# A change to a kernel

A Trainium2 kernel in raw Bass. Each change is traced through the code before it is run; then its result is given, and at the end why.

## The inputs

From the reference program:

~~~python
D_MODEL = 2048
BATCH = 1
SEQ = 256
DEPTH = 2
HEAD_DIM = 64
A_Q_HEADS = D_MODEL // (2 * HEAD_DIM)
A_KV_HEADS = 2
A_WINDOW = 128
B_HEADS = D_MODEL // (2 * HEAD_DIM)
C_HEADS = D_MODEL // HEAD_DIM
C_PAIRS = ((128, 1), (512, 4), (2048, 16))
BLOCK = 128
D_FF = ((8 * D_MODEL // 3 + 255) // 256) * 256
N_EVEN = (DEPTH + 1) // 2
N_ODD = DEPTH // 2
EVEN_IN = (A_Q_HEADS + 2 * A_KV_HEADS + 3 * B_HEADS) * HEAD_DIM
EVEN_OUT = (A_Q_HEADS + B_HEADS) * HEAD_DIM
ODD_IN = 3 * C_HEADS * HEAD_DIM
ODD_OUT = C_HEADS * HEAD_DIM
RMS_EPS = 1e-6
kernel_name = 'hybrid_swa_sink_stickbreak_dilated'
_drawn_inputs = setup_inputs
def setup_inputs(seed: int = 0) -> dict:
    key = jax.random.key(seed)
    ks = jax.random.split(key, 15)
    def normal(k, shape, scale):
        return jax.random.normal(k, shape, jnp.float32) * scale
    out_scale = (2.0 * DEPTH) ** -0.5
    return {
        'x': normal(ks[0], (BATCH, SEQ, D_MODEL), 1.0),
        'attn_norm': 1.0 + normal(ks[1], (DEPTH, D_MODEL), 0.1),
        'ffn_norm': 1.0 + normal(ks[2], (DEPTH, D_MODEL), 0.1),
        'even_w_in': normal(ks[3], (N_EVEN, D_MODEL, EVEN_IN), D_MODEL ** -0.5),
        'even_q_norm': 1.0 + normal(ks[4], (N_EVEN, HEAD_DIM), 0.1),
        'even_k_norm': 1.0 + normal(ks[5], (N_EVEN, HEAD_DIM), 0.1),
        'even_sinks': normal(ks[6], (N_EVEN, A_Q_HEADS), 0.5),
        'even_w_out': normal(ks[7], (N_EVEN, EVEN_OUT, D_MODEL), EVEN_OUT ** -0.5 * out_scale),
        'odd_w_in': normal(ks[8], (N_ODD, D_MODEL, ODD_IN), D_MODEL ** -0.5),
        'odd_q_norm': 1.0 + normal(ks[9], (N_ODD, HEAD_DIM), 0.1),
        'odd_k_norm': 1.0 + normal(ks[10], (N_ODD, HEAD_DIM), 0.1),
        'odd_w_out': normal(ks[11], (N_ODD, ODD_OUT, D_MODEL), ODD_OUT ** -0.5 * out_scale),
        'ffn_w_gate': normal(ks[12], (DEPTH, D_MODEL, D_FF), D_MODEL ** -0.5),
        'ffn_w_up': normal(ks[13], (DEPTH, D_MODEL, D_FF), D_MODEL ** -0.5),
        'ffn_w_down': normal(ks[14], (DEPTH, D_FF, D_MODEL), D_FF ** -0.5 * out_scale),
    }
def setup_inputs(seed=0):
    import zlib
    import numpy as np
    out = dict(_drawn_inputs(seed))
    spreads = {}
    factors = {'even_q_norm': 6.21,
     'even_k_norm': 5.646,
     'even_sinks': 23.683,
     'odd_q_norm': 4.162,
     'odd_k_norm': 4.096}
    for name, (base, spread) in spreads.items():
        noise = np.random.default_rng([zlib.crc32(name.encode()), seed]).standard_normal(out[name].shape)
        drawn = base * np.exp(spread * noise) if base else spread * noise
        out[name] = __import__('jax').numpy.asarray(drawn.astype(out[name].dtype))
    for name, factor in factors.items():
        out[name] = (out[name] * factor).astype(out[name].dtype)
    return out
~~~

## The kernel

This version passes the check below. Parts that the changes do not touch are left out, as marked.

~~~python
from contextlib import ExitStack, contextmanager
import numpy as np
import concourse.bass as bass
from concourse import mybir
F32 = mybir.dt.float32
F32R = mybir.dt.float32r
U16 = mybir.dt.uint16
ALU = mybir.AluOpType
ACT = mybir.ActivationFunctionType
AX_X = mybir.AxisListType.X
P = 128
HD = 64
GROUP = 8
NB = 512
CHUNK = 4 * NB
HALF = CHUNK // 2
RAW = 4
SPLIT = 4
AHEAD = 3
EPS = 1e-6
NEG = -1e30
S384 = 3 * P
PAIRS = GROUP // 2
VISITS_A = ((4, (), (0, 1)), (12, (0,), (2, 3)), (20, (1, 2), (4, 5)), (28, (3, 4), (6, 7)), (36, (5, 6), ()), (38, (7,), ()))
CHAINS_A = ((4, 9), (8, 13), (12, 17), (16, 21), (20, 25), (24, 29), (28, 33), (31, 36))
VISITS_B = ((40, 44, 47, 51, 54, 58, 62, 66, 70, 73, 76), (0, 1, 2, 3, None, 4, 5, 6, 7), 2)
TURN_A = (7, 9, 11, 13, 15, 17, 19, 20)
class Count:
    def __init__(self):
        self.c, self.per, self.i = 0, 0, None
    def past(self, n):
        return self.i is not None or self.c >= n
    def value(self, more=0, unit=1):
        at = (self.c + more) * unit
        return at if self.i is None else self.i * (self.per * unit) + at
    def slot(self, ring, more=0):
        assert self.per % ring == 0
        return (self.c + more) % ring
    def turn(self, ring, more=0, plus=0, unit=1):
        at = ((self.c + more) // ring + plus) * unit
        return at if self.i is None else self.i * (self.per // ring * unit) + at
# ... lines 42 to 46 left out
        self.xT = Count()
# ... lines 48 to 51 left out
        self.pair = Count()
        self.hT = Count()
        self.kt = Count()
        self.sets = [Count(), Count()]
    @contextmanager
    def loop(self, eng, rounds, sets=(0, 0), **per):
        known = {"half": self.half, "chunk": self.chunk, "norm": self.norm, "qkT": self.qkT, "pair": self.pair,
                 "hT": self.hT, "kt": self.kt}
        every = [(v, per.get(k, 0)) for k, v in known.items()] + list(zip(self.sets, sets))
        start = [v.c for v, _ in every]
        with eng.Fori(0, rounds) as i:
            for v, k in every:
                v.i, v.per = (i, k) if k else (None, 0)
            yield i
            for (v, k), c in zip(every, start):
                assert v.c == c + k, (v.c, c, k)
                v.i, v.c, v.per = None, c + rounds * k, 0
# ... lines 69 to 81 left out
def visit_steps(pv, qk, scored):
    gone = min(pv, default=0)
    return ([("pv", j, gone, scored) for j in pv] + [("qk", j, gone, scored) for j in qk]
            + [(what, j, gone, scored) for j in pv for what in ("hi", "lo")])
def chain_steps(j, t, at, merge):
    return [(what, j, 0, 0) for what, k in (("score", at), ("scale", at + 1), ("words", at + 2),
                                            ("merge low", merge), ("merge high", merge + 1)) if k == t]
def steps_a(t):
    out, scored = [], 0
    for v, pv, qk in VISITS_A:
        scored += len(qk)
        if v == t:
            out += visit_steps(pv, qk, scored)
    for j, (at, merge) in enumerate(CHAINS_A):
        out += chain_steps(j, t, at, merge)
    return out
# ... lines 98 to 132 left out
def decoder_kernel(nc, widths, x_in, attn_norm, ffn_norm, even_w_in, even_q_norm, even_k_norm, even_sinks,
                   even_w_out, odd_w_in, odd_q_norm, odd_k_norm, odd_w_out, w_gate, w_up, w_down,
                   consts, bias_in, out):
    _, SEQ, D = x_in.shape
    FF = w_gate.shape[2]
    MT = SEQ // P
    KT = D // P
    JB = D // NB
    FB = FF // NB
    FK = FF // P
    NA = even_sinks.shape[1]
    NC = D // HD
    CG = NC // GROUP
    assert MT == 2 and KT == 16 and JB == 4 and NA == 2 * GROUP and FF % NB == 0
    AQ, AK = NA * HD, 2 * HD
    OFF, at = {}, 0
# ... lines 149 to 151 left out
    BIG = ("b_keep", "b_mask", "tri", "ones")
    CONSTS = len(widths) - 1 - len(BIG) + 8 + 1
    HALVES = 4 + 8 * 8 + 2 * 4 * 8 + 3 * CG * 8 + 2 * (2 * FB * 8 + FK * 2)
    BQ = AQ + 2 * AK
    with ExitStack() as ctx:
        def sb(name, shape, dt, stack=ctx):
            return stack.enter_context(nc.sbuf_tensor(name, shape, dt))
        def sem(name):
            return ctx.enter_context(nc.semaphore(name))
# ... lines 161 to 163 left out
        w_lo = sb("w_lo", [P, SPLIT, HALF], F32R)
        xT_hi = sb("xT_hi", [P, KT, SEQ], F32R)
        xT_lo = sb("xT_lo", [P, KT, SEQ], F32R)
        x = sb("x", [P, MT, D], F32)
        with ExitStack() as s1:
            stage_hi = sb("stage_hi", [P, 4, SEQ], F32R, s1)
            stage_lo = sb("stage_lo", [P, 4, SEQ], F32R, s1)
            hT = sb("hT", [P, FK, SEQ], F32, s1)
            silu_g = sb("silu_g", [P, MT, NB], F32, s1)
            hid = sb("hid", [P, MT, NB], F32, s1)
            words = sb("words", [P, 2, MT, NB], U16, s1)
            wordsT = sb("wordsT", [P, 2, 4, SEQ], U16, s1)
        oT_hi = sb("oT_hi", [P, KT, SEQ], F32R)
        oT_lo = sb("oT_lo", [P, KT, SEQ], F32R)
        q_nat = sb("q_nat", [P, MT, NB], F32)
        k_nat = sb("k_nat", [P, MT, NB], F32)
        v_nat = sb("v_nat", [P, MT, NB], F32)
        qT = sb("qT", [P, 4, SEQ], F32)
        kT = sb("kT", [P, 4, SEQ], F32)
        sq = sb("sq", [P, MT, NB], F32)
        n_words = sq[:, :, :].rearrange("p m n -> p (m n)").bitcast(U16).rearrange("p (w m n) -> p w m n", w=2, m=MT)
# ... lines 185 to 197 left out
        ident = c["ident"]
        gains = sb("gains", [P, 2 * 2 * KT], F32)
        qk_gain = sb("qk_gain", [P, 4], F32)
        sinks = sb("sinks", [P, NA], F32)
        sumsq = sb("sumsq", [P, MT, JB], F32)
        msq = sb("msq", [P, MT], F32)
        rstd = sb("rstd", [P, MT], F32)
        hsum = sb("hsum", [P, MT * GROUP], F32)
        hrstd = sb("hrstd", [P, MT * GROUP], F32)
        smax = sb("smax", [P, 2, 2], F32)
        nmax = sb("nmax", [P, 2, 2], F32)
        den = sb("den", [P, 2, 2], F32)
        sink_e = sb("sink_e", [P, 2, 2], F32)
        rden = sb("rden", [P, 2, 2], F32)
        acc = [ctx.enter_context(nc.psum_tensor(f"acc{i}", [P, NB], F32)) for i in range(4)]
        work_all = ctx.enter_context(nc.psum_tensor("work", [P, 4, NB], F32))
        work = [work_all[:, i, :] for i in range(4)]
        down_bank = [work[0:2], acc[0:2], work[2:4], acc[2:4]]
        raw_loaded = [sem(f"raw_loaded{i}") for i in range(RAW)]
        first_loaded = sem("first_loaded")
        third_loaded = sem("third_loaded")
        zeros_made = sem("zeros_made")
        const_loaded = sem("const_loaded")
        big_loaded = sem("big_loaded")
        x_loaded = [sem(f"x_loaded{j}") for j in range(JB)]
        gain_loaded = sem("gain_loaded")
        bias_loaded = [sem(f"bias_loaded{i}") for i in range(2)]
        hi_ready = sem("hi_ready")
        lo_ready = sem("lo_ready")
        half_used = sem("half_used")
        acc_free = [sem(f"acc_free{i}") for i in range(2)]
        gainT_done = sem("gainT_done")
        gains_ready = sem("gains_ready")
        x_ready = sem("x_ready")
        xT_done = sem("xT_done")
        xhi_ready = sem("xhi_ready")
        xT_ready = sem("xT_ready")
        first_hi = sem("first_hi")
        first_lo = sem("first_lo")
        sumsq_ready = sem("sumsq_ready")
        msq_ready = sem("msq_ready")
        rstd_ready = sem("rstd_ready")
        hsum_ready = sem("hsum_ready")
        hrstd_ready = sem("hrstd_ready")
        normed = sem("normed")
        qkT_done = sem("qkT_done")
        qkT_ready = sem("qkT_ready")
        s_done = sem("s_done")
        s_ready = sem("s_ready")
        p_made = sem("p_made")
        mid_done = sem("mid_done")
        pt_ready = sem("pt_ready")
        pt_merged = sem("pt_merged")
        log_ready = sem("log_ready")
        mid_ready = sem("mid_ready")
        tri_made = sem("tri_made")
        thi_ready = sem("thi_ready")
        tlo_ready = sem("tlo_ready")
        o_done = sem("o_done")
        ohi_ready = sem("ohi_ready")
        oT_ready = sem("oT_ready")
        words_ready = sem("words_ready")
        p_split = sem("p_split")
        n_split = sem("n_split")
        n_turned = sem("n_turned")
        n_merged = sem("n_merged")
        n_ready = sem("n_ready")
        p_turned = [sem(f"p_turned{i}") for i in range(2)]
        wordsT_loaded = sem("wordsT_loaded")
        hT_ready = sem("hT_ready")
        shi_ready = sem("shi_ready")
# ... lines 269 to 281 left out
        stored = sem("stored")
        def xT_banks(j, pair):
            return (work[0:2], work[2:4], acc[0:2])[j % 2 if pair is None else pair]
        def heads_view(t):
            return t.rearrange("p m (h d) -> p (m h) d", d=HD)
        k_dup = k_nat[:, 0, :].rearrange("p (m n) -> p m n", m=MT)
        def score_banks(j):
            b0 = 2 * (j % 2)
            return work_all[:, b0:b0 + 2, 0:S384]
        def out_banks(j):
            b0 = 2 * (j % 2)
            return work_all[:, b0:b0 + 2, S384:NB]
        def cut(t):
            return t.rearrange("p h (b k) -> p h b k", k=P)[:, :, 0:3:2, :]
        def for_cut(t):
            return t[:, :].unsqueeze(1).unsqueeze(1).broadcast_to([P, 2, 2, P])
        def load_x(eng, j):
            eng.dma_start(x[:, :, j * NB:(j + 1) * NB],
                          x_in[0].rearrange("(m p) n -> p m n", p=P)[:, :, j * NB:(j + 1) * NB]
                          ).then_inc(x_loaded[j], 16)
        def taken_out(eng, n):
            for free, taken in zip(acc_free, n.sets):
                if taken.past(1):
                    eng.wait_ge(free, taken.value())
        TURNS_B = ((19, (29, 32), 35, q_nat, qT, NA // 2), (32, (38, 39), None, k_nat, kT, NA // 2),
                   (41, (53, 54), 55, q_nat, qT, NA // 2 + PAIRS), (49, (56, 57), None, k_nat, kT, NA // 2 + PAIRS))
        def walk(eng, e):
# ... lines 309 to 311 left out
            def half(**what):
                e.half(**what)
                n.half.c += 1
            def evacuate(dst, acc_set, pairs=0):
                e.evacuate(dst, acc_set, pairs)
                n.sets[acc_set].c += 1
            def xT(gain, j, needs=None, pair=None):
                e.xT(gain, j, needs, pair)
                n.xT.c += 1
            def norm_b(t):
                e.norm_b(t)
                n.norm.c += 1
            def qkT(src, dst, gain, gone=0):
                e.qkT(src, dst, gain, gone)
                n.qkT.c += 1
            def attend(slots, k, kind, kt0, layer_c=None, kv=None):
                steps = steps_a(k) if kind == "soft" else [step + (0,) for step in steps_at(slots, k)]
                for what, j, gone, scored in steps:
                    e.attend(what, j, gone, kind, kt0, layer_c, kv, scored)
                if k == slots[0][-1] + 1:
                    n.pair.c += sum(v is not None for v in slots[1])
            def nat_words(src, plain=False):
                e.nat_words(src, plain)
                n.turn.c += 1
# ... lines 336 to 356 left out
            def needed(x0, k):
                return (first_lo, 1) if x0 + k == 0 else (xT_ready, x0 + k // 2 + 1)
            def block(acc_set, src=(xT_hi, xT_lo), extra=None, first=False, added=None):
                x0 = n.xT.c // JB * JB if n.xT.c % JB else n.xT.c - JB
                for k in range(8):
                    half(src=src, kts=(2 * k, 2 * k + 1), acc_set=acc_set, start=k == 0, stop=k == 7,
                         needs=needed(x0, k) if first else None, added=added)
                    if extra:
                        extra(k)
            def residual(banks):
                e.residual(banks)
                n.x.c += 1
            def down_residual(j, behind=0):
                e.down_residual(j, behind)
                n.x.c += 1
            def rms(step):
                if 0 <= step < JB:
                    e.squares(step)
                if step == JB:
                    e.rms()
                    n.rms.c += 1
            def stick(t):
                attend(VISITS_B, t, "stick", NA // 2)
                for i, (words, merges, scale, src, dst, scored) in enumerate(TURNS_B):
                    if t in merges:
                        (e.nat_merge if dst is qT else e.key_merge)(dst, merges.index(t), i + 2, scored)
                    if t == scale:
                        e.nat_scale(HD ** -0.5, i + 2)
                    if t == words:
                        nat_words(src, True)
            def out_projection(gain, kind):
                src = (oT_hi, oT_lo)
                p0 = n.pair.c // (KT) * KT
# ... lines 390 to 414 left out
            def feed_forward(layer):
                x0 = n.x.c
                def with_gate(k):
                    if k == 1:
                        xT(2 + layer, 3, x0)
                    rms(k - 2)
# ... lines 421 to 426 left out
                def hidden(j, k):
                    if k == 1:
                        e.hidden_words()
                    if k == 3:
                        e.hidden_turn()
                    if k == 7:
                        e.hidden(j)
                        n.hT.c += 1
                def ff_block(j, extra=None):
                    block(0, extra=lambda k: hidden(j, k))
                    e.gate(0)
                    n.sets[0].c += 1
                    block(1, extra=extra)
                    e.up(1)
                    n.sets[1].c += 1
                def stage(kt, slot):
                    e.stage(kt, slot)
                    n.kt.c += 1
# ... lines 445 to 447 left out
                def rows(at, tiles=4, start=False):
                    for t in range(tiles):
                        half(down=0, stage=t, start=start and t == 0)
                        if start:
                            hidden(FB - 1, 2 * t)
                        stage(at + t + 1, (t + 1) % 4)
                        half(down=1, stage=t, start=start and t == 0)
                        if start:
                            hidden(FB - 1, 2 * t + 1)
# ... lines 457 to 484 left out
            def with_a_queries(k):
                if k in (1, 3):
                    xT(0, 2 + k // 2)
                rms(k - 3)
# ... lines 489 to 537 left out
            def with_queries(k):
                if k == 0:
                    down_residual(3, 1)
                if k == 1:
                    xT(1, 2, x0, pair=1)
                if k == 3:
                    xT(1, 3, x0 + 1, pair=0)
                rms(k - 2)
# ... lines 546 to 559 left out
        def nothing(*args, **named):
            return None
# ... lines 562 to 580 left out
        def _(sp):
            n = Counts()
            def chunk(src, tiles=None):
                if n.chunk.past(RAW):
                    sp.wait_ge(lo_ready, n.chunk.value(1 - RAW, unit=2))
                s = n.chunk.slot(RAW)
                dst = raw[:, s, :]
                if tiles:
                    dst = dst.rearrange("p (t n) -> p t n", t=tiles)
                sp.dma_start(dst, src).then_inc(raw_loaded[s], 16)
                n.chunk.c += 1
            def columns(w, cols, which=range(KT // 4), after=None):
                wv = w.rearrange("(c t p) n -> c p t n", t=4, p=P)
                for k in which:
                    chunk(wv[k][:, :, cols], 4)
                    if after and k in after:
                        after[k]()
            turned, turned_nat = Count(), Count()
            def turn_nat():
                turned_nat.c += 1
                sp.wait_ge(n_split, turned_nat.c)
                if turned_nat.c > 1:
                    sp.wait_ge(n_merged, 2 * (turned_nat.c - 1))
                sp.dma_start_transpose(n_wordsT[:, :, :, :, :].rearrange("p w m t q -> p (w m t) q"),
                                       n_words.rearrange("p w m n -> p (w m n)")).then_inc(n_turned, 16)
            def turn_weights():
                turned.c += 1
                b = (turned.c - 1) % 2
                sp.wait_ge(p_split, turned.c)
                if turned.c > 2:
                    sp.wait_ge(pt_merged, 2 * (turned.c - 2))
                sp.dma_start_transpose(p_wordsT[:, b, :, :, :].rearrange("p w h (k q) -> p (w h k) q", q=P),
                                       p_words[:, b, :, :, :].rearrange("p w h k -> p (w h k)")
                                       ).then_inc(p_turned[b], 16)
                if turned.c + 2 <= bias_in.shape[0]:
                    load_bias(turned.c + 1)
            def load_bias(s):
                if s >= 2:
                    sp.wait_ge(max_made, s - 1)
                sp.dma_start(bias[:, s % 2, :, :], bias_in[s]).then_inc(bias_loaded[s % 2], 16)
            def after(turns, chunks):
                return {k: turns[c] for k, c in chunks if c in turns}
            def out_projection(w, turns={}):
                for which in (range(3), [3]):
                    for j in range(JB):
                        first = 3 * j if len(which) == 3 else 12 + j
                        columns(w, slice(j * NB, (j + 1) * NB), which,
                                after(turns, [(k, first + i) for i, k in enumerate(which)]))
            def feed_forward(layer):
                with n.loop(sp, FB, chunk=8) as j:
                    columns(w_gate[layer], bass.ds(j * NB, NB))
                    columns(w_up[layer], bass.ds(j * NB, NB))
                with n.loop(sp, FK // 4 - 1, chunk=4) as j:
                    for t in range(4):
                        chunk(w_down[layer][bass.ds(j * (4 * P) + t * P, P), :])
                for t in (FK - 4, FK - 3):
                    chunk(w_down[layer][t * P:(t + 1) * P, :])
                rest = w_down[layer][(FK - 2) * P:, :].rearrange("(t p) n -> p t n", p=P)
                for b in range(2):
                    chunk(rest[:, :, b * HALF:(b + 1) * HALF], 2)
# ... lines 641 to 643 left out
            def in_halves(k, loaded, after_first=None):
                for h in range(2):
                    sp.dma_start(raw[:, k, h * HALF:(h + 1) * HALF].rearrange("p (t n) -> p t n", t=2),
                                 first[2 * k + h][:, :, 0:NB]).then_inc(loaded if h == 0 else raw_loaded[k], 16)
                    if h == 0 and after_first:
                        after_first()
                n.chunk.c += 1
            in_halves(0, first_loaded, lambda: load_x(sp, 1))
            for k in range(1, KT // 4):
                if k == 1:
                    in_halves(1, third_loaded)
# ... lines 655 to 690 left out
            def begin():
                for name in widths:
                    if name not in BIG and name != "ident":
                        pool.dma_start(c[name][:, :],
                                       consts[:, OFF[name]:OFF[name] + widths[name]]).then_inc(const_loaded, 16)
                for col, g in enumerate((even_q_norm, even_k_norm, odd_q_norm, odd_k_norm)):
                    for r in range(2):
                        pool.dma_start(qk_gain[r * HD:(r + 1) * HD, col:col + 1],
                                       g.rearrange("a d -> d a")).then_inc(const_loaded, 16)
                pool.dma_start(sinks[:, :], even_sinks[0:1, :].broadcast_to([P, NA])).then_inc(const_loaded, 16)
                pool.wait_ge(const_loaded, 16 * CONSTS)
            def rms():
                pool.wait_ge(msq_ready, e.n.rms.value(1))
                pool.tensor_tensor(rstd[:, :], msq[:, :], c["half"][:, 0:MT], ALU.pow).then_inc(rstd_ready, 1)
            def norm_b(t):
                pool.wait_ge(hsum_ready, e.n.norm.value(1))
                w = GROUP if t is k_dup else MT * GROUP
                pool.tensor_tensor(hrstd[:, 0:w], hsum[:, 0:w], c["half"][:, 0:w], ALU.pow).then_inc(hrstd_ready, 1)
# ... lines 709 to 725 left out
        def _(act):
            def split(more):
# ... lines 728 to 733 left out
                else:
                    act.wait_ge(raw_loaded[r // 2], n.half.turn(2 * RAW, more, plus=1, unit=16))
                if n.half.i is not None or n.half.c + more >= SPLIT:
                    act.wait_ge(half_used, n.half.value(more + 1 - SPLIT))
                act.activation(w_hi[:, s, :], raw[:, r // 2, (r % 2) * HALF:(r % 2 + 1) * HALF],
                               ACT.Copy).then_inc(hi_ready, 1)
            def begin():
                for r, g in ((0, attn_norm), (2 * KT, ffn_norm)):
                    act.dma_start(s_buf[r:r + 2 * KT, 0, 0:P],
                                  g.rearrange("l (t p) -> (l t) p", p=P)).then_inc(gain_loaded, 16)
                act.preload_act_table_set("natural_log_exp_and_others")
                act.wait_ge(gainT_done, 1)
                act.activation(gains[:, :], work[3][:, 0:4 * KT], ACT.Copy).then_inc(gains_ready, 1)
                act.wait_ge(gains_ready, 1)
            def evacuate(dst, acc_set, pairs):
# ... lines 749 to 754 left out
                    act.wait_ge(n_split, n.turn.c)
                elif n.qkT.past(1):
                    act.wait_ge(qkT_done, n.qkT.value())
                for m in range(MT):
                    last = act.activation(dst[:, m, :], acc[2 * acc_set + m][:, :], ACT.Copy, scale=rstd[:, m:m + 1])
                last.then_inc(acc_free[acc_set], 1)
            def nat_merge(dst, w, turn, scored):
                if w == 0:
                    act.wait_ge(n_turned, 16 * turn)
                    act.wait_ge(s_done, scored)
                whole = dst[:, :, :].rearrange("p t s -> p (t s)").bitcast(U16).rearrange(
                    "p (t m q w) -> p t m q w", t=4, m=MT, w=2)
                for m in range(MT):
                    last = act.activation(whole[:, :, m, :, w], n_wordsT[:, w, m, :, :], ACT.Copy)
                last.then_inc(n_merged, 1)
            def nat_scale(by, turn):
                act.wait_ge(n_merged, 2 * turn)
                act.activation(qT[:, :, :], qT[:, :, :], ACT.Copy, scale=by).then_inc(n_ready, 1)
            def evacuate_kv(acc_set):
                act.wait_ge(half_used, e.n.half.value())
                act.wait_ge(rstd_ready, 1)
                for m in range(MT):
                    for g in range(2):
                        for r in range(2):
                            act.activation(k_dup[:, m, (2 * g + r) * HD:(2 * g + r + 1) * HD],
                                           acc[2 * acc_set + m][:, g * HD:(g + 1) * HD], ACT.Copy,
                                           scale=rstd[:, m:m + 1])
                    last = act.activation(v_nat[:, m, 0:AK], acc[2 * acc_set + m][:, AK:2 * AK], ACT.Copy,
                                          scale=rstd[:, m:m + 1])
                last.then_inc(acc_free[acc_set], 1)
            def first_tiles():
                act.wait_ge(xT_done, 1)
                for kt in range(2):
                    last = act.activation(xT_hi[:, kt, :], xT_banks(0, None)[0][:, kt * SEQ:(kt + 1) * SEQ],
                                          ACT.Copy, scale=gains[:, kt:kt + 1])
                last.then_inc(first_hi, 1)
            def xT_high(gain, j, needs, pair):
                act.wait_ge(xT_done, e.n.xT.value(1))
                for t in range(0 if e.n.xT.c else 2, 4):
                    kt = 4 * j + t
                    last = act.activation(xT_hi[:, kt, :],
                                          xT_banks(j, pair)[t // 2][:, (t % 2) * SEQ:(t % 2 + 1) * SEQ],
                                          ACT.Copy, scale=gains[:, gain * KT + kt:gain * KT + kt + 1])
                last.then_inc(xhi_ready, 1)
            def squares(j):
                n = e.n
                if n.rms.c == 0:
                    act.wait_ge(x_loaded[j], 16)
                else:
                    act.wait_ge(x_ready, n.x.c - JB + j + 1)
                if n.rms.c or j:
                    act.wait_ge(sumsq_ready, n.rms.c * JB + j)
                for m in range(MT):
                    waste = (t_buf, p_buf)[m][:, :, :].rearrange("p a b -> p (a b)")[:, 0:NB]
                    last = act.activation(waste, x[:, m, j * NB:(j + 1) * NB], ACT.Square,
                                          accum_out=sumsq[:, m, j:j + 1])
                last.then_inc(sumsq_ready, 1)
            def qkT(src, dst, gain, gone):
                act.wait_ge(qkT_done, e.n.qkT.value(1))
                if e.n.qkT.c == 0 and e.n.qkT.i is None:
                    act.wait_ge(qgain_made, 1)
                banks = work[2:4] if dst is kT else work[0:2]
                if src is k_dup:
                    banks = banks[0:1]
                scale = qk_gain[:, gain:gain + 1]
                for b, bank in enumerate(banks):
                    last = act.activation(dst[:, 2 * b:2 * b + 2, :].rearrange("p a b -> p (a b)"), bank[:, :],
                                          ACT.Copy, scale=scale)
                last.then_inc(qkT_ready, 1)
            def attend(what, j, gone, kind, kt0, slope, kv, scored=None):
                n = e.n
                pair = n.pair.value(j + 1)
                before = n.pair.value(j) if n.pair.past(1) or j else None
                two = kind == "soft"
                if what == "hi":
                    act.wait_ge(o_done, pair)
                    if two:
                        act.wait_ge(s_done, n.pair.value(scored))
                    dst = oT_hi[:, bass.ds(kt0 + j, 1), :].rearrange("p a (m q) -> p (a m) q", m=MT)
                    act.activation(dst, out_banks(j), ACT.Copy).then_inc(ohi_ready, 1)
                soft = pair if kv is not None else pair - NA // 2
                if what in ("merge low", "merge high"):
# ... lines 837 to 841 left out
                    act.activation(whole[:, :, w], p_wordsT[:, b, w, :, :].rearrange("p h k -> p (h k)"),
                                   ACT.Copy).then_inc(pt_merged, 1)
                if (what, kind) == ("rest", "stick"):
                    if pair == NA // 2 + 1:
                        act.wait_ge(big_loaded, 16 * len(BIG))
                        act.activation(tri_r[:, :], c["tri"][:, :], ACT.Copy).then_inc(tri_made, 1)
                    act.wait_ge(mid_ready, pair)
                    act.activation(t_hi[:, :, :], t_buf[:, :, :], ACT.Copy).then_inc(thi_ready, 1)
                if (what, kind) == ("mid", "stick"):
                    act.wait_ge(s_ready, pair)
# ... lines 852 to 864 left out
                if (what, kind) == ("qk", "stick"):
# ... lines 866 to 869 left out
                    act.wait_ge(abs_ready, k)
                    act.activation(s_buf[:, :, :], s_buf[:, :, :], ACT.Exp, scale=-1.0).then_inc(exp_ready, 1)
                    act.wait_ge(exp_ready, k)
                    act.activation(s_buf[:, :, :], s_buf[:, :, :], ACT.Ln, bias=1.0).then_inc(log_ready, 1)
            def gate(acc_set):
                n = e.n
                act.wait_ge(half_used, n.half.value())
                act.wait_ge(rstd_ready, n.rms.value())
                if n.sets[1].past(1):
                    act.wait_ge(acc_free[1], n.sets[1].value())
                for m in range(MT):
                    last = act.activation(silu_g[:, m, :], acc[2 * acc_set + m][:, :], ACT.Silu,
                                          scale=rstd[:, m:m + 1])
                last.then_inc(acc_free[acc_set], 1)
            def hidden_turn():
                n = e.n
                act.wait_ge(words_ready, n.hT.value(1))
                act.nop(nofuse=True)
                for w in range(2):
                    for m in range(MT):
                        act.dma_start_transpose(wordsT[:, w, :, m * P:(m + 1) * P],
                                                words[:, w, m, :]).then_inc(wordsT_loaded, 16)
            def stage(kt, t):
                n = e.n
                act.wait_ge(hT_ready, n.hT.value())
                if n.kt.past(4):
                    act.wait_ge(half_used, n.half.value(-4))
                act.activation(stage_hi[:, t, :], hT[:, bass.ds(kt, 1), :].rearrange("p a b -> p (a b)"),
                               ACT.Copy).then_inc(shi_ready, 1)
            e = Steps(begin=begin, first_tiles=first_tiles, first_split=split, half=lambda **w: split(AHEAD), evacuate=evacuate,
                      evacuate_kv=evacuate_kv, xT=xT_high, squares=squares, qkT=qkT, attend=attend,
                      gate=gate, hidden_turn=hidden_turn, stage=stage, nat_merge=nat_merge, nat_scale=nat_scale)
            walk(act, e)
        @block.vector
        def _(dve):
            def split(more):
                n = e.n
                if n.half.i is None and n.half.c + more >= HALVES:
                    return
                s, r = n.half.slot(SPLIT, more), n.half.slot(2 * RAW, more)
                dve.wait_ge(hi_ready, n.half.value(more + 1))
                dve.tensor_tensor(w_lo[:, s, :], raw[:, r // 2, (r % 2) * HALF:(r % 2 + 1) * HALF],
                                  w_hi[:, s, :].bitcast(F32), ALU.subtract).then_inc(lo_ready, 1)
            def begin():
                dve.memset(q_nat[:, 0, 0:2 * P], 0.0).then_inc(zeros_made, 1)
            def first_split(k):
                if k < AHEAD - 1:
                    split(k)
            def evacuate_kv(acc_set):
                dve.wait_ge(const_loaded, 16 * CONSTS)
                dve.tensor_scalar(qk_gain[:, 0:1], qk_gain[:, 0:1], HD ** -0.5, None, ALU.mult)
                dve.scalar_tensor_tensor(out=qk_gain[:, 2:3], in0=qk_gain[:, 2:3], scalar=HD ** -0.5,
                                         in1=qk_gain[:, 3:4], op0=ALU.mult, op1=ALU.mult).then_inc(qgain_made, 1)
            def nat_words(src, plain):
                n = e.n
                if n.norm.c <= 3:
                    return
                dve.wait_ge(normed, n.norm.value())
                if n.turn.c:
                    dve.wait_ge(n_turned, 16 * n.turn.c)
                pairs = src[:, :, :].rearrange("p m n -> p (m n)").bitcast(U16).rearrange("p (n w) -> p n w", w=2)
                for w in range(2):
                    last = dve.tensor_copy(n_words[:, w, :, :].rearrange("p m n -> p (m n)"), pairs[:, :, w])
                last.then_inc(n_split, 1)
            def first_tiles():
                dve.wait_ge(first_hi, 1)
                for kt in range(2):
                    last = dve.scalar_tensor_tensor(
                        out=xT_lo[:, kt, :], in0=xT_banks(0, None)[0][:, kt * SEQ:(kt + 1) * SEQ],
                        scalar=gains[:, kt:kt + 1], in1=xT_hi[:, kt, :].bitcast(F32), op0=ALU.mult, op1=ALU.subtract)
                last.then_inc(first_lo, 1)
            def key_merge(dst, w, turn, scored):
                if w == 0:
                    dve.wait_ge(n_turned, 16 * turn)
                    dve.wait_ge(s_done, scored)
                whole = dst[:, :, :].rearrange("p t s -> p (t s)").bitcast(U16).rearrange(
                    "p (t m q w) -> p t m q w", t=4, m=MT, w=2)
                for m in range(MT):
                    last = dve.tensor_copy(whole[:, :, m, :, w], n_wordsT[:, w, m, :, :])
                last.then_inc(n_merged, 1)
            def xT_low(gain, j, needs, pair):
                dve.wait_ge(xhi_ready, e.n.xT.value(1))
                for t in range(0 if e.n.xT.c else 2, 4):
                    kt = 4 * j + t
                    last = dve.scalar_tensor_tensor(
                        out=xT_lo[:, kt, :], in0=xT_banks(j, pair)[t // 2][:, (t % 2) * SEQ:(t % 2 + 1) * SEQ],
                        scalar=gains[:, gain * KT + kt:gain * KT + kt + 1], in1=xT_hi[:, kt, :].bitcast(F32),
                        op0=ALU.mult, op1=ALU.subtract)
                last.then_inc(xT_ready, 1)
            def rms():
                k = e.n.rms.value(1)
                dve.wait_ge(sumsq_ready, k * JB)
                dve.tensor_reduce(msq[:, :], sumsq[:, :, :], AX_X, ALU.add).then_inc(sum_made, 1)
                dve.wait_ge(sum_made, k)
                dve.tensor_scalar(msq[:, :], msq[:, :], 1.0 / D, EPS, ALU.mult, ALU.add).then_inc(msq_ready, 1)
            def norm_a(t):
                k = e.n.norm.value(1)
                v = heads_view(t)
                w = v.shape[1]
                sqv = sq[:, :, :].rearrange("p m n -> p (m n)")[:, 0:w * HD].rearrange("p (h d) -> p h d", d=HD)
                taken_out(dve, e.n)
                if e.n.turn.c:
                    dve.wait_ge(n_turned, 16 * e.n.turn.c)
                dve.tensor_tensor(sqv, v, v, ALU.mult).then_inc(sq_made, 1)
                dve.wait_ge(sq_made, k)
                dve.tensor_reduce(hsum[:, 0:w], sqv, AX_X, ALU.add).then_inc(hsum_made, 1)
                dve.wait_ge(hsum_made, k)
                dve.tensor_scalar(hsum[:, 0:w], hsum[:, 0:w], 1.0 / HD, EPS, ALU.mult, ALU.add).then_inc(hsum_ready, 1)
            def norm_b(t):
                v = heads_view(t)
                w = v.shape[1]
                dve.wait_ge(hrstd_ready, e.n.norm.value(1))
                dve.tensor_tensor(v, v, hrstd[:, 0:w].unsqueeze(2).broadcast_to([P, w, HD]),
                                  ALU.mult).then_inc(normed, 1)
            def attend(what, j, gone, kind, kt0, slope, kv, scored=None):
                n = e.n
                pair = n.pair.value(j + 1)
                soft = pair if kv is not None else pair - NA // 2
# ... lines 988 to 1000 left out
                if what == "score":
# ... lines 1002 to 1021 left out
                    last.then_inc(s_ready, 1)
                if (what, kind) == ("scale", "soft"):
                    dve.wait_ge(p_made, soft)
                    if kv is not None:
# ... lines 1026 to 1034 left out
                if what == "words":
# ... lines 1036 to 1042 left out
                    last.then_inc(p_split, 1)
                if (what, kind) == ("scale", "stick"):
                    stick = pair - NA // 2
                    dve.wait_ge(log_ready, stick)
# ... lines 1047 to 1056 left out
            def partial(banks, j):
                n = e.n
                dve.wait_ge(half_used, n.half.value())
                dve.wait_ge(sumsq_ready, n.rms.value(unit=JB))
                for m in range(MT):
                    xs = x[:, m, j * NB:(j + 1) * NB]
                    last = dve.tensor_tensor(xs, banks[m][:, :], xs, ALU.add)
                last.then_inc(acc_free[j % 2], 1)
            def residual(banks):
                n = e.n
                j = n.x.c % JB
                dve.wait_ge(half_used, n.half.value())
                for s in range(2):
                    dve.wait_ge(acc_free[s], n.sets[s].value())
                for m in range(MT):
                    xs = x[:, m, j * NB:(j + 1) * NB]
                    last = dve.tensor_tensor(xs, banks[m][:, :], xs, ALU.add)
                last.then_inc(x_ready, 1)
            def down_residual(j, behind):
                n = e.n
                final = n.x.c >= 3 * JB
                halves = n.x.c // (2 * JB) * 2 + j // 2
                dve.wait_ge(sumsq_ready, n.rms.value(unit=JB))
                for m in range(MT):
                    at = MT * (j % 2) + m
# ... lines 1082 to 1091 left out
            def up(acc_set):
                n = e.n
                dve.wait_ge(half_used, n.half.value())
                dve.wait_ge(acc_free[0], n.sets[0].value())
                if n.hT.past(1):
                    dve.wait_ge(words_ready, n.hT.value())
                for m in range(MT):
                    last = dve.scalar_tensor_tensor(out=hid[:, m, :], in0=acc[2 * acc_set + m][:, :],
                                                    scalar=rstd[:, m:m + 1], in1=silu_g[:, m, :],
                                                    op0=ALU.mult, op1=ALU.mult)
                last.then_inc(acc_free[acc_set], 1)
            def hidden_words():
                n = e.n
                dve.wait_ge(acc_free[1], n.sets[1].value())
                if n.hT.past(1):
                    dve.wait_ge(wordsT_loaded, n.hT.value(unit=4 * 16))
                pairs = hid[:, :, :].rearrange("p m n -> p (m n)").bitcast(U16).rearrange("p (n w) -> p n w", w=2)
                for w in range(2):
                    last = dve.tensor_copy(words[:, w, :, :].rearrange("p m n -> p (m n)"), pairs[:, :, w])
                last.then_inc(words_ready, 1)
            def hidden(j):
                n = e.n
                dve.wait_ge(wordsT_loaded, n.hT.value(1, unit=4 * 16))
                pairs = hT[:, bass.ds(j * 4, 4), :].rearrange("p a q -> p (a q)").bitcast(U16)
                for w in range(2):
                    last = dve.tensor_copy(pairs.rearrange("p (n w) -> p n w", w=2)[:, :, w],
                                           wordsT[:, w, :, :].rearrange("p a q -> p (a q)"))
                last.then_inc(hT_ready, 1)
            def stage(kt, t):
                dve.wait_ge(shi_ready, e.n.kt.value(1))
                dve.tensor_tensor(stage_lo[:, t, :], hT[:, bass.ds(kt, 1), :].rearrange("p a b -> p (a b)"),
                                  stage_hi[:, t, :].bitcast(F32), ALU.subtract).then_inc(slo_ready, 1)
# ... lines 1124 to 1129 left out
        def _(pe):
            scored_soft = Count()
            def keep_busy(times):
                for _ in range(times):
                    pe.matmul(acc[0][:, 0:P], q_nat[:, 0, 0:P], q_nat[:, 0, P:2 * P], start=True, stop=True)
            def begin():
                pe.wait_ge(zeros_made, 1)
                keep_busy(11)
                pe.wait_ge(gain_loaded, 16 * 3)
                pe.transpose(work[3][:, 0:4 * KT], s_buf[0:4 * KT, 0, 0:P],
                             ident[0:4 * KT, 0:4 * KT]).then_inc(gainT_done, 1)
            def three(out_ps, x_hi, x_lo, wh, wl, start, stop):
                pe.matmul(out_ps, x_hi, wh, start=start, stop=False)
                pe.matmul(out_ps, x_hi, wl, start=False, stop=False)
                return pe.matmul(out_ps, x_lo, wh, start=False, stop=stop)
            def half(src=None, kts=None, acc_set=None, start=False, stop=False, width=NB, needs=None,
# ... lines 1146 to 1162 left out
                else:
                    if down == 0:
                        pe.wait_ge(slo_ready, n.kt.value(-staged_since))
                    if start:
                        pe.wait_ge(acc_free[down], n.sets[down].value())
# ... lines 1168 to 1176 left out
            def four_by_two(src, banks, tiles=4):
                for t in range(tiles):
                    for m in range(MT):
                        at = (t % 2) * SEQ + m * P
                        last = pe.transpose(banks[t // 2][:, at:at + P], src(m, t), ident[:, :])
                return last
            def xT(gain, j, needs, pair):
                n = e.n
                if needs is None:
                    pe.wait_ge(x_loaded[j], 16)
                else:
                    pe.wait_ge(x_ready, needs)
                if n.xT.c >= 2:
                    pe.wait_ge(xT_ready, n.xT.c - 1)
                if n.xT.c == 1:
                    pe.wait_ge(gains_ready, 1)
                four_by_two(lambda m, t: x[:, m, (4 * j + t) * P:(4 * j + t + 1) * P],
                            xT_banks(j, pair)).then_inc(xT_done, 1)
            def qkT(src, dst, gain, gone):
                n = e.n
                pe.wait_ge(normed, n.norm.value())
                if dst is kT and n.pair.past(1):
                    pe.wait_ge(oT_ready, n.pair.value())
                if dst is qT and scored_soft.c:
                    pe.wait_ge(max_made, gone + 2)
                    pe.wait_ge(oT_ready, gone)
                banks = work[2:4] if dst is kT else work[0:2]
                four_by_two(lambda m, t: src[:, m, t * P:(t + 1) * P], banks,
                            2 if src is k_dup else 4).then_inc(qkT_done, 1)
# ... lines 1206 to 1277 left out
_INS = ['x', 'attn_norm', 'ffn_norm', 'even_w_in', 'even_q_norm', 'even_k_norm', 'even_sinks', 'even_w_out',
        'odd_w_in', 'odd_q_norm', 'odd_k_norm', 'odd_w_out', 'ffn_w_gate', 'ffn_w_up', 'ffn_w_down']
def kernel(**inputs):
# ... lines 1281 to 1287 left out
    for name, a in [(name, inputs[name]) for name in _INS] + [('consts', consts), ('bias', bias)]:
        a = _np.ascontiguousarray(a)
        arrays[f"in_{name}_dram"] = a
        args.append(nc.dram_tensor(f"in_{name}_dram", a.shape, _mybir.dt.from_np(a.dtype), kind="ExternalInput").ap())
    args.append(nc.dram_tensor("out_0_dram", inputs['x'].shape, _mybir.dt.float32, kind="ExternalOutput").ap())
# ... lines 1293 to 1296 left out
~~~

## The check

Each version is built for the chip and then run in the instruction-level simulator with its race detector on. The run must end, and the outputs must be finite and agree with the reference within bounds. A version can fail by a data race, a semaphore race, a deadlock, NaN or inf, wrong values, a read of memory that it has not written, or a refusal by the build. The simulator fills memory that was never written with NaN and refuses most reads of bytes that still belong to an earlier tile.

## Change 1, to the kernel above

~~~diff
--- before.py
+++ after.py
@@ -232,7 +232,6 @@
         xT_done = sem("xT_done")
         xhi_ready = sem("xhi_ready")
         xT_ready = sem("xT_ready")
-        first_hi = sem("first_hi")
         first_lo = sem("first_lo")
         sumsq_ready = sem("sumsq_ready")
         msq_ready = sem("msq_ready")
@@ -787,7 +786,7 @@
                 for kt in range(2):
                     last = act.activation(xT_hi[:, kt, :], xT_banks(0, None)[0][:, kt * SEQ:(kt + 1) * SEQ],
                                           ACT.Copy, scale=gains[:, kt:kt + 1])
-                last.then_inc(first_hi, 1)
+                last.then_inc(xhi_ready, 1)
             def xT_high(gain, j, needs, pair):
                 act.wait_ge(xT_done, e.n.xT.value(1))
                 for t in range(0 if e.n.xT.c else 2, 4):
@@ -795,7 +794,8 @@
                     last = act.activation(xT_hi[:, kt, :],
                                           xT_banks(j, pair)[t // 2][:, (t % 2) * SEQ:(t % 2 + 1) * SEQ],
                                           ACT.Copy, scale=gains[:, gain * KT + kt:gain * KT + kt + 1])
-                last.then_inc(xhi_ready, 1)
+                    if t % 2:
+                        last.then_inc(xhi_ready, 1)
             def squares(j):
                 n = e.n
                 if n.rms.c == 0:
@@ -932,7 +932,7 @@
                     last = dve.tensor_copy(n_words[:, w, :, :].rearrange("p m n -> p (m n)"), pairs[:, :, w])
                 last.then_inc(n_split, 1)
             def first_tiles():
-                dve.wait_ge(first_hi, 1)
+                dve.wait_ge(xhi_ready, 1)
                 for kt in range(2):
                     last = dve.scalar_tensor_tensor(
                         out=xT_lo[:, kt, :], in0=xT_banks(0, None)[0][:, kt * SEQ:(kt + 1) * SEQ],
@@ -948,9 +948,10 @@
                     last = dve.tensor_copy(whole[:, :, m, :, w], n_wordsT[:, w, m, :, :])
                 last.then_inc(n_merged, 1)
             def xT_low(gain, j, needs, pair):
-                dve.wait_ge(xhi_ready, e.n.xT.value(1))
                 for t in range(0 if e.n.xT.c else 2, 4):
                     kt = 4 * j + t
+                    if t % 2 == 0:
+                        dve.wait_ge(xhi_ready, e.n.xT.value(unit=2) + t // 2 + 1)
                     last = dve.scalar_tensor_tensor(
                         out=xT_lo[:, kt, :], in0=xT_banks(j, pair)[t // 2][:, (t % 2) * SEQ:(t % 2 + 1) * SEQ],
                         scalar=gains[:, gain * KT + kt:gain * KT + kt + 1], in1=xT_hi[:, kt, :].bitcast(F32),
~~~

### Trace

1. The diff, hunk by hunk.
 - The semaphore `first_hi` is removed from the declarations.
 - ACT `first_tiles` now increments `xhi_ready`; it writes `xT_hi` tiles 0 and 1 from `work[0]`.
 - ACT `xT_high` increments `xhi_ready` after every odd `t` instead of once per call.
 - DVE `first_tiles` waits `xhi_ready >= 1`.
 - DVE `xT_low` moves its wait into the loop, at even `t`, with `e.n.xT.value(unit=2) + t // 2 + 1`. It reads `xT_hi` and the two transpose banks and writes `xT_lo`.

2. Increments, by hand. `first_tiles` gives 1. The first `xT_high` has `e.n.xT.c` = 0, so `range(0 if e.n.xT.c else 2, 4)` runs t = 2, 3. Only t = 3 increments, giving 2. The second call (c = 1) runs t = 0..3 and gives 3 after t = 1 and 4 after t = 3. Call c ends at 2c + 2. A middle call c = 7 gives 15 and 16. If there are 16 calls (four norms of four), the last, c = 15, gives 31 and 32.

3. Waits, by hand. For c = 0, t = 2 the target is 0 + 1 + 1 = 2. For c = 1 it is 3 at t = 0 and 4 at t = 2. For c = 7 it is 15 and 16; for c = 15, 31 and 32. Each target equals the increment of its own pair of tiles. Could the method call misread its arguments? `value(self, more=0, unit=1)` with `unit=2` returns `c * 2` while `i` is None. The `known` dictionary of `loop` has no xT entry, so `i` stays None. The wrapper calls `e.xT(...)` before `n.xT.c += 1`, so both engines see the same c.

4. Does the pair increment cover both tiles? The increment sits on the odd activation, behind the even one on ACT. The Trainium skill states in its PSUM page that the ScalarE queue is strict FIFO and that an increment attached to an engine instruction fires on completion. The former code had one increment cover four activations; the new one covers two. Both `xT_hi` tiles named by t and t+1 are therefore written before DVE reads them.

5. The new overlap: DVE can read tiles 0 and 1 while ACT reads tiles 2 and 3. Can they meet in one PSUM bank? The bank is `xT_banks(j, pair)[t // 2]`: t = 0, 1 gives the first and t = 2, 3 the second. `work[i]` is `work_all[:, i, :]` of 512 fp32, or 2 KiB, so neighbours are separate banks; `acc[0]` and `acc[1]` are separate tensors of one bank each. The skill's PSUM page says even two reads collide in one bank and quadrant, but different banks run clean. DVE enters the second bank only after the t = 3 increment, so the overlap remains on distinct banks.

6. Start-up: DVE `first_tiles` reads `work[0]` after count 1 while ACT `xT_high` may read `work[1]`. The tiles are `xT_hi[:, 0:2]` against `[:, 2:4]`, so the bytes are disjoint too. The exact call site of `first_tiles` is left out. The printed callbacks share one walk, and whichever of the two comes first, DVE's target 2 implies that both start-up increments happened; in the natural order, target 1 names tiles 0 and 1.

7. Reuse of banks and tiles. PE `xT` waits `xT_ready >= n.xT.c - 1` before it overwrites. DVE still gives one `xT_ready` per call, on t = 3, after waiting for the full ACT pair. Thus `xT_ready` still implies that ACT and DVE have finished both banks. PE's `needed` uses `first_lo` and `xT_ready` only, with unchanged counts. Overwriting `xT_lo` is still behind `xT_done`: the t = 1 activation follows ACT's `wait_ge(xT_done, e.n.xT.value(1))`, and the DVE write waits for it.

8. Deadlock? For c of 1 or more, ACT has no wait between t = 0 and t = 3, so count 2c + 1 is always followed by 2c + 2. DVE's new wait needs nothing later from DVE.

9. Semaphore race? All printed increments of `xhi_ready` are on ACT in program order, waits rise on DVE, and nothing clears it. A stale user of `first_hi` or of the old `xhi_ready` count could exist in the omitted parts, such as `half`. None of the printed lines shows one, and the operands' `needs` tuples name other semaphores.

10. Operands are unchanged in dtype, shape and memory, and no space is added. One semaphore fewer is used.

11. Weighing: the riskiest new access is DVE's read of the first bank and of `xT_hi` tiles 0 and 1 during ACT's work on tiles 2 and 3. It is closed by the `xhi_ready` target 2c + 1 and the `t // 2` bank index. No fault is met in the printed code, so the forecast is that the version passes, with omitted users of the changed count as the residual risk.

Verdict before the run: it passes the check (chance of passing: 93 in 100).

### Result

The version passed the check. It also gave the right result on a Trainium2 chip.

## Why change 1 passed

A near version failed with a data race:

~~~text
PsumBankConflict: PSUM bank conflict (core 0): DVE READ(work) and the earlier Activation READ(work) both use PSUM bank 4, partitions 0-31, and nothing orders them: the earlier instruction is Activation instruction #5 and engine DVE is only synchronized with Activation instructions through #4.
Prior Instruction I-800 : ACT Activation out=[dt.float32r@xT_hi_set+256:[[4096, 128], [1, 256]]] in=[dt.float32@work_set+256:[[2048, 128], [1, 256]], 0, dt.float32@gains_set+1:[[64, 128], [1, 1]], 0] func=ActivationFunctionType.Copy  update:S[xhi_ready]++1
[cut]
~~~

From that version to this one:

~~~diff
--- before.py
+++ after.py
@@ -785,13 +785,16 @@
                 act.wait_ge(xT_done, 1)
                 for kt in range(2):
-                    act.activation(xT_hi[:, kt, :], xT_banks(0, None)[0][:, kt * SEQ:(kt + 1) * SEQ],
-                                   ACT.Copy, scale=gains[:, kt:kt + 1]).then_inc(xhi_ready, 1)
+                    last = act.activation(xT_hi[:, kt, :], xT_banks(0, None)[0][:, kt * SEQ:(kt + 1) * SEQ],
+                                          ACT.Copy, scale=gains[:, kt:kt + 1])
+                last.then_inc(xhi_ready, 1)
             def xT_high(gain, j, needs, pair):
                 act.wait_ge(xT_done, e.n.xT.value(1))
                 for t in range(0 if e.n.xT.c else 2, 4):
                     kt = 4 * j + t
-                    act.activation(xT_hi[:, kt, :],
-                                     xT_banks(j, pair)[t // 2][:, (t % 2) * SEQ:(t % 2 + 1) * SEQ],
-                                     ACT.Copy, scale=gains[:, gain * KT + kt:gain * KT + kt + 1]).then_inc(xhi_ready, 1)
+                    last = act.activation(xT_hi[:, kt, :],
+                                          xT_banks(j, pair)[t // 2][:, (t % 2) * SEQ:(t % 2 + 1) * SEQ],
+                                          ACT.Copy, scale=gains[:, gain * KT + kt:gain * KT + kt + 1])
+                    if t % 2:
+                        last.then_inc(xhi_ready, 1)
             def squares(j):
                 n = e.n
@@ -930,6 +933,6 @@
                 last.then_inc(n_split, 1)
             def first_tiles():
+                dve.wait_ge(xhi_ready, 1)
                 for kt in range(2):
-                    dve.wait_ge(xhi_ready, kt + 1)
                     last = dve.scalar_tensor_tensor(
                         out=xT_lo[:, kt, :], in0=xT_banks(0, None)[0][:, kt * SEQ:(kt + 1) * SEQ],
@@ -948,5 +951,6 @@
                 for t in range(0 if e.n.xT.c else 2, 4):
                     kt = 4 * j + t
-                    dve.wait_ge(xhi_ready, e.n.xT.value(unit=4) + t + 1)
+                    if t % 2 == 0:
+                        dve.wait_ge(xhi_ready, e.n.xT.value(unit=2) + t // 2 + 1)
                     last = dve.scalar_tensor_tensor(
                         out=xT_lo[:, kt, :], in0=xT_banks(j, pair)[t // 2][:, (t % 2) * SEQ:(t % 2 + 1) * SEQ],
~~~

The place most easily broken is the PSUM bank shared by each pair of tiles. `xT_banks(j, pair)[t // 2]` puts t = 0, 1 in one bank and t = 2, 3 in the other. ACT now increments `xhi_ready` only under `if t % 2:`, and DVE waits for `e.n.xT.value(unit=2) + t // 2 + 1`. DVE therefore enters a bank after both ACT reads of it, while ACT may already be in the other bank. `first_tiles` keeps the same rule through `last.then_inc(xhi_ready, 1)` after its loop.

The near version signalled after every tile. The earlier access, I-800, is the ACT read at `work_set+256` with `gains_set+1`, which is kt = 1 of `first_tiles`. DVE was synchronized only through Activation #4, so its read is very likely kt = 0, released by `xhi_ready` at 1. Both are in `work[0]`, which the message calls bank 4.

The deciding rule is that two engines may not access one bank and quadrant at once, even for reads of disjoint columns. It comes from the Trainium skill's PSUM page, and the message agrees. Both this version's simulator and chip runs passed; no chip run of the near version is shown.

The trace in hindsight. The forecast was right. Step 5 decided it: bytes alone were not enough, and `t // 2` separates the banks. Steps 2 and 3 hold on recount: pairs end at 2c + 1 and 2c + 2, so call 7 gives 15 and 16. Step 4 is false in one case: "The former code had one increment cover four activations" holds for c of 1 or more, but at c = 0 the range is 2, 3 and it covered two. Its FIFO argument stands. Step 6 rested partly on an omitted call site, and step 9 left open an unseen user of `first_hi` or of the old count. The pass settles that no such user broke the build or the checked run.

To carry over. When a producer's semaphore is made finer so that a second engine can start earlier on the same PSUM data, check that each increment falls after the producer's last access to that bank and quadrant, reads included, not merely after the tile's bytes.
